# A change to a kernel

A Trainium2 kernel in Tile. Each change is traced through the code before it is run; then its result is given, and at the end why.

## The inputs

From the reference program:

~~~python
D_MODEL = 1024
BATCH = 1
SEQ = 512
DEPTH = 4
CTX_LEN = 256
GRID_W = 64
N_MIXERS = 3
N_CONV_LAYERS = (DEPTH + 2) // N_MIXERS
N_RWKV_LAYERS = (DEPTH + 1) // N_MIXERS
N_ATTN_LAYERS = DEPTH // N_MIXERS
CONV_WIDTH = 31
RWKV_HEAD = 64
RWKV_HEADS = D_MODEL // RWKV_HEAD
DECAY_LORA = 64
ICLR_LORA = 64
ATTN_HEAD = 128
ATTN_Q_HEADS = D_MODEL // 64
ATTN_KV_HEADS = ATTN_Q_HEADS // 2
ATTN_GROUP = ATTN_Q_HEADS // ATTN_KV_HEADS
ATTN_QW = ATTN_Q_HEADS * ATTN_HEAD
ATTN_KVW = ATTN_KV_HEADS * ATTN_HEAD
Q_BLOCK = 128
ROPE_THETA = 10000.0
AXIS_DIM = ATTN_HEAD // 2
NORM_EPS = 1e-6
LN_EPS = 1e-5
GN_EPS = 64e-5
kernel_name = "hybrid_conv_rwkv7_gqa_prefix_dit"
~~~

The reference program's inputs, by name, type and shape:

~~~text
x: float32 [1, 512, 1024]
c: float32 [1, 1024]
ctx: float32 [1, 256, 1024]
c_ctx: float32 [1024]
norm_g: float32 [4, 1024]
mod_w: float32 [4, 1024, 3072]
mod_b: float32 [4, 3072]
conv_w_in: float32 [2, 1024, 3072]
conv_dw: float32 [2, 31, 1024]
conv_db: float32 [2, 1024]
conv_ln_g: float32 [2, 1024]
conv_ln_b: float32 [2, 1024]
conv_w_out: float32 [2, 1024, 1024]
rwkv_mu: float32 [1, 6, 1024]
rwkv_w_r: float32 [1, 1024, 1024]
rwkv_w_k: float32 [1, 1024, 1024]
rwkv_w_v: float32 [1, 1024, 1024]
rwkv_w_g: float32 [1, 1024, 1024]
rwkv_w0: float32 [1, 2, 1024]
rwkv_w1: float32 [1, 2, 1024, 64]
rwkv_w2: float32 [1, 2, 64, 1024]
rwkv_a0: float32 [1, 2, 1024]
rwkv_a1: float32 [1, 2, 1024, 64]
rwkv_a2: float32 [1, 2, 64, 1024]
rwkv_k_k: float32 [1, 1024]
rwkv_k_a: float32 [1, 1024]
rwkv_r_k: float32 [1, 16, 64]
rwkv_ln_g: float32 [1, 1024]
rwkv_ln_b: float32 [1, 1024]
rwkv_w_o: float32 [1, 1024, 1024]
attn_w_in: float32 [1, 1024, 6144]
attn_q_g: float32 [1, 128]
attn_k_g: float32 [1, 128]
attn_w_out: float32 [1, 2048, 1024]
final_g: float32 [1024]
~~~

## The kernel

This version passes the check below. Parts that the changes do not touch are left out, as marked.

~~~python
from contextlib import ExitStack
import numpy as np
import concourse.bass as bass
import concourse.tile as tile
from concourse import mybir
F32 = mybir.dt.float32
F32R = mybir.dt.float32r
AF = mybir.ActivationFunctionType
ALU = mybir.AluOpType
AX = mybir.AxisListType
PSUM = bass.MemoryType.PSUM
DRAM = bass.MemoryType.DRAM
D = 1024
P = 128
NT = D // P
CTX = 256
SEQ = 512
TOK = CTX + SEQ
CW = 31
PAD = CW // 2
DEPTH = 4
C_ID, C_ONE, C_BLK, C_TRI, C_MASK, C_END = 0, 128, 256, 384, 512, 640
def shape_constants():
# ... lines 24 to 30 left out
    c[:, C_MASK:C_MASK + P] = np.tile(m, (2, 1))
# ... lines 32 to 41 left out
class Trunk:
    def __init__(self, tc, I, out, upto=DEPTH, dumps=None):
        self.tc, self.nc, self.I, self.out = tc, tc.nc, I, out
        self.upto, self.dumps = upto, dumps or {}
    marks = None
    def mark(self, label):
        if self.marks is not None:
            self.marks.append((int(self.nc.get_next_instruction_name()[2:]), label))
    def vec(self, name, n=1):
        b = self.vbase[name]
        return self.VT[:, b:b + NT * n]
    def load_vectors(self, ctx):
        nc, tc, I = self.nc, self.tc, self.I
        rows = []
        def add(name, ap, n):
            rows.append((name, ap, n * NT))
# ... lines 58 to 74 left out
        self.VT = self.cp.tile([P, nt * P], F32, name="VT")
        self.vbase = {}
        with tc.tile_pool(name="vr", bufs=1) as vp, tc.tile_pool(name="vps", bufs=2, space=PSUM) as vps:
            VR = vp.tile([P, nt, P], F32, name="VR")
# ... lines 79 to 89 left out
            for t in range(nt):
                ps = vps.tile([P, P], F32, name="vps")
                nc.tensor.transpose(ps, VR[:, t, :], self.ident)
                nc.vector.tensor_copy(self.VT[:, t * P:(t + 1) * P], ps)
    def wload(self, src, kt, cols, lo_eng):
        nc = self.nc
        n = kt * cols
        raw = self.wp.tile([P, 1024], F32, tag="wraw", name="wraw")
        nc.sync.dma_start(raw[:, :n].rearrange("p (k c) -> p k c", c=cols),
                          src.rearrange("(k p) c -> p k c", p=P))
        hi = self.wp.tile([P, 1024], F32R, tag="whi", name="whi")
        nc.scalar.activation(hi[:, :n], raw[:, :n], AF.Copy)
        lo = self.wp.tile([P, 1024], F32R, tag="wlo", name="wlo")
        lo_eng.tensor_tensor(out=lo[:, :n], in0=raw[:, :n], in1=hi.bitcast(F32)[:, :n], op=ALU.subtract)
        return (hi[:, :n].rearrange("p (k c) -> p k c", c=cols),
                lo[:, :n].rearrange("p (k c) -> p k c", c=cols))
    def mm3(self, segs, w, x, kt, m0=0, m=P, k0=0, first=True, last=True):
        nc = self.nc
        (wh, wl), (xh, xl) = w, x
        for k in range(kt):
            for i, (a, b) in enumerate(((wh, xh), (wh, xl), (wl, xh))):
                for ps, ts in segs:
                    nc.tensor.matmul(ps, a[:, k, m0:m0 + m], b[k0 + k][:, ts],
                                     start=first and k == 0 and i == 0,
                                     stop=last and k == kt - 1 and i == 2)
    def modulation(self, i):
# ... lines 116 to 118 left out
        for n in range(6):
            ps = self.ps_s.tile([P, 512], F32, tag="sm", name="mps")
            for h in range(2):
                raw = self.mp.tile([P, 4, 512], F32, tag="mraw", name="mraw")
# ... lines 123 to 128 left out
            row = self.mp.tile([2, 512], F32, tag="mrow", name="mrow")
            nc.vector.tensor_copy(row, ps[0:2, :])
            pt = self.ps_s.tile([P, 512], F32, tag="sm", name="mpt")
# ... lines 132 to 142 left out
    def shift_c(self, i, m, s):
        return self.modT[i][:, m, s:s + 1]
    def gate_c(self, i, m, s):
        return self.modT[i][:, 16 + m, s:s + 1]
    def stat_begin(self, lat_only=False):
        self.stat_ps = self.ps_b.tile([P, 1024], F32, tag="big", name="stat")
        self.stat_segs = [(0, CTX, SEQ)] if lat_only else [(0, CTX, SEQ), (512, 0, CTX)]
    def stat_add(self, m):
        nc = self.nc
        sq = self.tp.tile([P, TOK], F32, tag="sq", name="sq")
        for o, t0, n in self.stat_segs:
            nc.scalar.activation(sq[:, t0:t0 + n], self.xs(m, o // 512), AF.Square)
            nc.tensor.matmul(self.stat_ps[:, o:o + n], self.mean_m, sq[:, t0:t0 + n],
                             start=(m == 0), stop=(m == NT - 1))
    def stat_end(self):
        nc = self.nc
        self.rpool = ExitStack()
        rp = self.rpool.enter_context(self.tc.tile_pool(name="rp", bufs=1, side="right"))
        self.R = R = rp.tile([P, TOK], F32, tag="R", name="R", bufs=1)
        for o, t0, n in self.stat_segs:
            nc.scalar.activation(R[:, t0:t0 + n], self.stat_ps[:, o:o + n], AF.Sqrt, bias=self.eps_n)
            nc.vector.reciprocal(R[:, t0:t0 + n], R[:, t0:t0 + n])
    def segs_of(self, lat_only):
        return [(0, CTX, SEQ)] if lat_only else [(0, CTX, SEQ), (1, 0, CTX)]
    def normed(self, i, R, lat_only):
        nc = self.nc
        out = []
        for m in range(NT):
            hh, hl = self.hhi[:, m, :], self.hlo[:, m, :]
            t = self.tp.tile([P, TOK], F32, tag="t", name="t")
# ... lines 173 to 179 left out
    def conv_layer(self, i, j, lat_only, filler):
        nc, tc, I = self.nc, self.tc, self.I
# ... lines 182 to 195 left out
        with tc.tile_pool(name="cv", bufs=1) as cv, tc.tile_pool(name="cd", bufs=1, space=DRAM) as cd:
            SGD = [cd.tile([P, TOK], F32, name=f"SGD{m}", tag=f"SGD{m}") for m in range(NT)]
            Y = [cv.tile([P, nout], F32, name=f"Y{m}", tag=f"Y{m}") for m in range(NT)]
            hx = self.hx
            for m in range(NT):
                pss = []
                for part in (1, 0, 2):
                    w = self.wload(w_in[:, part * D + m * P: part * D + (m + 1) * P], NT, P, nc.gpsimd)
                    ps = self.ps_b.tile([P, 1024], F32, tag="big", name="cps")
# ... lines 205 to 208 left out
                th = cv.tile([P, 1024], F32, tag="th", name="th")
                nn = 512 + (0 if lat_only else CTX)
                nc.scalar.activation(th[:, :nn], pb[:, :nn], AF.Tanh, scale=0.5)
                yp = cv.tile([P, width], F32, tag="yp", name="yp", bufs=2)
# ... lines 213 to 219 left out
                sg = cv.tile([P, TOK], F32, tag="sg", name="sg", bufs=2)
# ... lines 221 to 227 left out
                a2 = cv.tile([P, nout], F32, tag="a2", name="a2")
                for q in range(npool):
# ... lines 230 to 233 left out
                    else:
                        a3 = cv.tile([P, nout], F32, tag="a3", name="a3")
# ... lines 236 to 245 left out
            pm = self.ps_b.tile([P, 1024], F32, tag="big", name="pm")
            pq = self.ps_b.tile([P, 1024], F32, tag="big", name="pq")
            for m in range(NT):
                sq = self.tp.tile([P, 783], F32, tag="sq", name="sqy")
# ... lines 250 to 258 left out
            mean = cv.tile([P, TOK], F32, tag="a2", name="mean")
            rs = cv.tile([P, TOK], F32, tag="a3", name="rs")
            m2 = self.tp.tile([P, TOK], F32, tag="t", name="m2")
# ... lines 262 to 266 left out
            for m in range(NT):
                z = self.tp.tile([P, TOK], F32, tag="t", name="z")
                sg = cv.tile([P, TOK], F32, tag="sg", name="sg2", bufs=2)
# ... lines 270 to 281 left out
    def out_proj(self, i, w_out, y, segs):
# ... lines 283 to 285 left out
        for m in range(NT):
            w = self.wload(w_out[:, m * P:(m + 1) * P], NT, P, nc.gpsimd)
            ps = self.ps_b.tile([P, 1024], F32, tag="big", name="ops")
# ... lines 289 to 297 left out
    def rwkv_layer(self, i, dr):
        nc, tc, I = self.nc, self.tc, self.I
        keep = lambda n: [dr.tile([P, TOK], F32, name=f"{n}{m}", tag=f"{n}{m}") for m in range(NT)]
        self.dv, self.dbv, self.dg, self.dy = (keep(n) for n in ("dv", "dbv", "dg", "dy"))
        self.dF = [dr.tile([P, 6, TOK], F32, name=f"dF{m}", tag=f"dF{m}") for m in range(NT)]
        self.dvar = dr.tile([2 * NT, TOK], F32, name="dvar", tag="dvar")
# ... lines 304 to 307 left out
        with tc.tile_pool(name="rk", bufs=1) as rk:
            self.T = [rk.tile([P, TOK], F32, name=f"T{d}", tag=f"T{d}") for d in range(2)]
# ... lines 310 to 314 left out
            self.MS = rk.tile([P, 4, NT], F32, name="MS")
# ... lines 316 to 321 left out
            self.KB = rk.tile([P, 2, NT], F32, name="KB")
            nc.vector.tensor_scalar(out=self.KB[:, 0, :], in0=ka, scalar1=-1.0, scalar2=2.0, op0=ALU.mult, op1=ALU.add)
            nc.vector.tensor_scalar(out=self.KB[:, 1, :], in0=ka, scalar1=0.5, scalar2=None, op0=ALU.mult)
            self.a0h = rk.tile([P, 2 * NT], F32, name="a0h")
# ... lines 326 to 336 left out
        with ExitStack() as c3:
            self.open_pools(c3)
            hp = c3.enter_context(tc.tile_pool(name="yp", bufs=1))
            yh = hp.tile([P, NT, TOK], F32R, name="yh")
            yl = hp.tile([P, NT, TOK], F32R, name="yl")
            rs = hp.tile([2 * NT, TOK], F32, name="rs")
# ... lines 343 to 346 left out
            sel = hp.tile([2 * NT, NT, P], F32, name="sel")
            nc.vector.tensor_copy(sel.rearrange("r m (a c) -> r (m a) c", c=64),
                                  self.ident[0:2 * NT, 0:2 * NT].unsqueeze(2).to_broadcast([2 * NT, 2 * NT, 64]))
            for m in range(NT):
                y = self.tp.tile([P, TOK], F32, tag="t", name="yt")
                nc.sync.dma_start(y, self.dy[m])
                g = self.tp.tile([P, 2, TOK], F32, tag="yg", name="yg")
                nc.sync.dma_start(g[:, 0, :], self.dbv[m])
                nc.sync.dma_start(g[:, 1, :], self.dg[m])
                pr = self.ps_b.tile([P, 1024], F32, tag="big", name="pr")
# ... lines 357 to 366 left out
    def rwkv_features(self, i, c1):
        nc, tc, I = self.nc, self.tc, self.I
        hp = c1.enter_context(tc.tile_pool(name="h1", bufs=1))
        self.mark("L1norm")
        W, MB = TOK + 3, 10
        H = [hp.tile([P, W], F32, name=f"H{m}", tag=f"H{m}") for m in range(NT)]
        XX = [hp.tile([P, W - 2], F32, name=f"XX{m}", tag=f"XX{m}") for m in range(NT)]
        segs = [(0, CTX + 1, CTX, SEQ), (1, 0, 0, CTX)]
        for m in range(NT):
# ... lines 376 to 382 left out
            t = self.tp.tile([P, 783], F32, tag="sq", name="nb")
# ... lines 384 to 389 left out
        fp = c1.enter_context(tc.tile_pool(name="f1", bufs=1))
        mu = self.vec("mu", 6)
        class Mix:
            def __init__(mx, n):
                mx.n, mx.h, mx.l = n, [], []
            def step(mx):
# ... lines 396 to 398 left out
                t = self.tp.tile([P, 783], F32, tag="mt", name="mt")
# ... lines 400 to 402 left out
                h = fp.tile([P, W - 2], F32R, tag="mh", name="mh", bufs=MB)
                nc.scalar.activation(h, t, AF.Copy)
                l = fp.tile([P, W - 2], F32R, tag="ml", name="ml", bufs=MB)
# ... lines 406 to 408 left out
            def all(mx):
                for _ in range(NT):
                    mx.step()
                return mx.h, mx.l
        self.mark("L1lora")
        def project(w, x):
            ps = self.ps_b.tile([P, 1024], F32, tag="big", name="pps")
            self.mm3([(ps[:, 0:CTX], slice(0, CTX)), (ps[:, 512:1024], slice(CTX + 1, CTX + 1 + SEQ))], w, x, NT)
            return ps
        psegs = [(0, 0, CTX), (512, CTX, SEQ)]
        def evac(dst, ps, f):
            for o, t0, n in psegs:
                f(dst[:, t0:t0 + n], ps[:, o:o + n], t0, n)
        def lora(x, name):
            wr = self.wp.tile([P, 1024], F32, tag="wraw", name="lraw")
            wv = wr.rearrange("p (k c) -> p k c", c=P)
            for d in range(2):
                nc.sync.dma_start(wv[:, :, 64 * d:64 * d + 64], I[name][0][d].rearrange("(k p) c -> p k c", p=P))
            hi = self.wp.tile([P, 1024], F32R, tag="whi", name="lhi")
            nc.scalar.activation(hi, wr, AF.Copy)
            lo = self.wp.tile([P, 1024], F32R, tag="wlo", name="llo")
            nc.vector.tensor_tensor(out=lo, in0=wr, in1=hi.bitcast(F32), op=ALU.subtract)
            return (hi.rearrange("p (k c) -> p k c", c=P), lo.rearrange("p (k c) -> p k c", c=P)), x
        def wcol(name, m):
            return self.wload(I[name][0][:, m * P:(m + 1) * P], NT, P, nc.vector)
# ... lines 434 to 447 left out
        HA, HB = slice(0, 64), slice(64, 128)
        m1, m4, mk, mv, mr, mg = (Mix(n) for n in (1, 4, 2, 3, 0, 5))
        A2 = fp.tile([P, D], F32, name="A2")
        nc.sync.dma_start(A2, I["rwkv_a2"][0].rearrange("d l c -> (d l) c"))
        AL = fp.tile([P, TOK], F32, name="AL")
# ... lines 453 to 465 left out
        def k_body(m, ps):
            k = self.tp.tile([P, TOK], F32, tag="t", name="k")
            evac(k, ps, lambda d, p, t0, n: nc.scalar.activation(d, p, AF.Copy))
            for n, h in ((1, HA), (0, HB)):
                nc.sync.dma_start(self.dF[m][h, n, :], k[h])
            kp = fp.tile([P, TOK], F32, tag="f0", name="kp", bufs=2)
            nc.gpsimd.tensor_scalar(out=kp, in0=k, scalar1=self.vec("k_k")[:, m:m + 1], scalar2=0.0, op0=ALU.mult, op1=ALU.add)
            sq = self.tp.tile([P, TOK], F32, tag="sq", name="ksq")
            nc.scalar.activation(sq, kp, AF.Square)
            return kp, sq
        def k_post(m, st):
            kp, sq = st
            pn = self.ps_b.tile([P, 1024], F32, tag="big", name="pn")
            rn = fp.tile([P, TOK], F32, tag="f1", name="rn")
            for o, t0, n in psegs:
                nc.tensor.matmul(pn[:, o:o + n], self.blk, sq[:, t0:t0 + n], start=True, stop=True)
                nc.scalar.activation(rn[:, t0:t0 + n], pn[:, o:o + n], AF.Sqrt, bias=self.eps_k)
            nc.vector.reciprocal(rn, rn)
            nc.gpsimd.tensor_tensor(out=kp, in0=kp, in1=rn, op=ALU.mult)
            for n, h in ((0, HA), (1, HB), (2, slice(0, P))):
                nc.sync.dma_start(self.dF[m][h, n, :], kp[h])
        last = phase("L1k", "rwkv_w_k", mk, mv, k_body, k_post, ahead)
        ahead = [wcol("rwkv_w_v", 0), wcol("rwkv_w_v", 1)]
        def v_body(m, ps):
            v = self.tp.tile([P, TOK], F32, tag="t", name="v")
            evac(v, ps, lambda d, p, t0, n: nc.scalar.activation(d, p, AF.Copy))
            nc.sync.dma_start(self.dv[m], v)
            if m == 0:
                last()
        def none(m, st):
            pass
        phase("L1v", "rwkv_w_v", mv, mr, v_body, none, ahead)
        ahead = [wcol("rwkv_w_r", 0), wcol("rwkv_w_r", 1)]
        def r_body(m, ps):
            r = self.tp.tile([P, TOK], F32, tag="t", name="r")
# ... lines 501 to 503 left out
            for d in range(2):
                pa = self.ps_b.tile([P, 1024], F32, tag="big", name="pa")
                w = slice(64 * d, 64 * d + 64)
                t = fp.tile([P, TOK], F32, tag=f"f{d}", name=f"ta{d}", bufs=2 - d)
# ... lines 508 to 513 left out
            k = self.tp.tile([P, TOK], F32, tag="mt2", name="kl")
            for n, h in ((1, HA), (0, HB)):
                nc.sync.dma_start(k[h], self.dF[m][h, n, :])
            q = self.tp.tile([P, TOK], F32, tag="sq", name="q")
            nc.vector.scalar_tensor_tensor(out=q, in0=k, scalar=self.vec("r_k")[:, m:m + 1], in1=r, op0=ALU.mult, op1=ALU.mult)
            u = fp.tile([P, TOK], F32, tag="f2", name="u")
# ... lines 520 to 524 left out
        def r_post(m, q):
            pb = self.ps_b.tile([P, 1024], F32, tag="big", name="pb")
            v = self.tp.tile([P, TOK], F32, tag="mt2", name="vl")
            nc.sync.dma_start(v, self.dv[m])
            bv = fp.tile([P, TOK], F32, tag="f3", name="bv")
            for o, t0, n in psegs:
                nc.tensor.matmul(pb[:, o:o + n], self.blk, q[:, t0:t0 + n], start=True, stop=True)
                nc.vector.tensor_tensor(out=bv[:, t0:t0 + n], in0=pb[:, o:o + n], in1=v[:, t0:t0 + n], op=ALU.mult)
            nc.sync.dma_start(self.dbv[m], bv)
        last2 = phase("L1r", "rwkv_w_r", mr, mg, r_body, r_post, ahead)
        ahead = [wcol("rwkv_w_g", 0), wcol("rwkv_w_g", 1)]
        def g_body(m, ps):
            g = self.tp.tile([P, TOK], F32, tag="t", name="g")
            evac(g, ps, lambda d, p, t0, n: nc.scalar.activation(d, p, AF.Silu))
            nc.sync.dma_start(self.dg[m], g)
            if m == 0:
                last2()
        phase("L1g", "rwkv_w_g", mg, None, g_body, none, ahead)
    def rwkv_scan(self, c2):
        nc, tc = self.nc, self.tc
        C = 64
        HF = 384
        NQ = 6
        EH = -float(np.exp(-0.5))
        tr = c2.enter_context(tc.tile_pool(name="tr", bufs=1))
        sc = c2.enter_context(tc.tile_pool(name="scn", bufs=2))
        ds = c2.enter_context(tc.tile_pool(name="dsc", bufs=2, space=DRAM))
        ps = c2.enter_context(tc.tile_pool(name="pscan", bufs=1, space=PSUM))
        ident = self.ident
        A, B = slice(0, 64), slice(64, 128)
        self.mark("L1scan")
        RW = [sc.tile([P, P], F32, name=f"RW{d}{e}", tag=f"RW{d}{e}", bufs=1) for d in range(2) for e in range(2)]
# ... lines 557 to 560 left out
        ARP = sc.tile([P, NQ, 2 * P], F32, name="ARP", tag="ARP", bufs=1)
        nc.gpsimd.memset(ARP[A, :, P:], 0.0)
        nc.gpsimd.memset(ARP[B, :, 0:P], 0.0)
        V = [sc.tile([P, HF + 2 * C], F32, name=f"V{d}", tag=f"V{d}", bufs=1) for d in range(2)]
# ... lines 565 to 567 left out
        blk2 = sc.tile([P, 2], F32, name="blk2", tag="blk2", bufs=1)
        nc.vector.tensor_copy(blk2, self.blk64[:, ::C])
        def pieces(h, d):
            if d == 0:
                return [(0, h * HF, HF)]
            return [(0, CTX + HF, HF - CTX), (HF - CTX, 0, CTX)] if h == 0 else [(0, CTX, HF)]
        def sm(name, tag="sm", bufs=3):
            return ps.tile([P, 512], F32, tag=tag, name=name, bufs=bufs)
        def aux(name):
            return sm(name, "aux", 1)
        ch = lambda a: a.rearrange("p (q t) -> p q t", t=C)
        def feats(p, h, d, G):
            F = tr.tile([P, 5, HF], F32, tag="F", name="F")
# ... lines 581 to 596 left out
            sg = tr.tile([P, HF], F32, tag="sg", name="sg")
# ... lines 598 to 604 left out
            def slot(s):
                M = tr.tile([P, HF], F32, tag="M", name="M")
                nc.gpsimd.tensor_scalar(out=M, in0=F[:, 4, :], scalar1=self.MS[:, 2 * s + 1, p:p + 1],
                                        scalar2=self.MS[:, 2 * s, p:p + 1], op0=ALU.mult, op1=ALU.add)
                nc.gpsimd.tensor_tensor(out=F[:, s, :], in0=F[:, s, :], in1=M, op=ALU.mult)
            slot(0)
            yield
            Dt = tr.tile([P, NQ, C + 1], F32, tag="Dt", name="Dt")
            iD = tr.tile([P, HF], F32, tag="sg", name="iD")
# ... lines 614 to 618 left out
            G["A", h, d] = Ah = sc.tile([P, NQ, C], F32, tag="A", name="A", bufs=2)
            nc.gpsimd.tensor_tensor(out=Ah, in0=ch(fv[2]), in1=Dt[:, :, 0:C], op=ALU.mult)
            DC = sc.tile([P, NQ], F32, tag="DC", name="DC", bufs=11)
            nc.vector.tensor_copy(DC.unsqueeze(2), Dt[:, :, C:])
            yield
            R = sc.tile([P, NQ, C], F32, tag="R", name="R", bufs=11)
# ... lines 625 to 629 left out
            BK = tr.tile([P, NQ, 2, C], F32, tag="BK", name="BK")
# ... lines 631 to 634 left out
        def grams(p, h, d, G):
            BK = G["BK", h, d]
            GM = sc.tile([P, NQ, 2 * P], F32, tag="GM", name="GM", bufs=10)
            G["GM", h, d] = GM
            pg = {}
            def gram(u):
                if u % 2 == 0:
                    pg[u] = sm("pg").rearrange("p (e c) -> p e c", c=2 * P)
                nc.tensor.matmul(pg[u - u % 2][:, u % 2, :], BK[:, u].rearrange("p s t -> p (s t)"), ARP[:, u, :], start=True, stop=True)
            def mask(u):
                nc.vector.tensor_tensor(out=GM[:, u:u + 2, :].rearrange("p e (a c) -> p (e a) c", c=P),
                                        in0=pg[u].rearrange("p e (a c) -> p (e a) c", c=P),
                                        in1=self.mask.unsqueeze(1).to_broadcast([P, 4, P]), op=ALU.mult)
# ... lines 648 to 655 left out
            yield
            mask(2)
            gram(4)
            yield
            gram(5)
            yield
            BKT = sc.tile([P, NQ, P], F32, tag="BKT", name="BKT", bufs=10)
            G["BKT", h, d] = BKT
            pt = {}
            def turn(u):
                pt[u] = sm("pt").rearrange("p (e c) -> p e c", c=P)
                for e in range(3):
                    nc.tensor.transpose(pt[u][:, e, :], BK[:, u + e].rearrange("p s t -> p (s t)"), ident)
            mask(4)
            u0 = (h * 2 + d) * NQ
            for hd, rows in ((0, A), (1, B)):
                r0, c0 = hd * C, hd * P
                nc.sync.dma_start(G["gw"][hd, u0:u0 + NQ].rearrange("u s t -> s u t"), GM[r0:r0 + 32, :, c0:c0 + C])
                nc.sync.dma_start(G["gn"][hd, u0:u0 + NQ].rearrange("u s t -> s u t"), GM[r0 + 32:r0 + C, :, c0 + 32:c0 + C])
                nc.sync.dma_start(GM[rows, :, c0:c0 + C], G["A", h, d][rows])
            turn(0)
            yield
            nc.scalar.activation(BKT[:, 0:3, :], pt[0][:, 0:3], AF.Copy)
            turn(3)
            yield
            nc.scalar.activation(BKT[:, 3:6, :], pt[3][:, 0:3], AF.Copy)
            yield
        def values(p, h, G):
            VT = sc.tile([P, 2, NQ, P], F32, tag="VT", name="VT", bufs=3)
            G["VT", h] = VT
            pend = None
            for d in range(2):
                if d == 0:
                    dst = V[d][:, C:C + HF]
                else:
                    Vr = tr.tile([P, HF], F32, tag="Vr", name="Vr")
                    dst = Vr
                for o, t0, w in pieces(h, d):
                    nc.sync.dma_start(dst[:, o:o + w], self.dv[p][:, t0:t0 + w])
            yield
            for d in range(2):
                for w0, n in ((0, 4), (4, 3)):
                    pt = aux("pv").rearrange("p (e c) -> p e c", c=P)
                    for e in range(n):
                        w = w0 + e
                        nc.tensor.transpose(pt[:, e, :], V[d][:, w * C:(w + 2) * C], ident)
                    yield
                    na = min(n, NQ - w0)
                    nc.vector.tensor_copy(VT[B, d, w0:w0 + na, 0:C], pt[B, 0:na, 0:C])
                    b0 = 1 if w0 == 0 else 0
                    nc.scalar.activation(VT[A, d, w0 + b0 - 1:w0 + n - 1, C:2 * C], pt[A, b0:n, C:2 * C], AF.Copy)
                    if d == 0 and w0 == 0:
                        nc.scalar.activation(V[1][:, C:C + HF], Vr[:, ::-1], AF.Copy)
                    yield
        def load_inverse(G):
            G["inst"] = inst = tr.tile([P, 32, 32], F32, tag="inst", name="inst")
            for hd in range(2):
                nc.sync.dma_start(inst[hd * 48:hd * 48 + 24], G["gw"][hd][:, :, 0:32])
                nc.sync.dma_start(inst[hd * 48 + 24:hd * 48 + 48], G["gn"][hd])
        def inverse(p, G):
            inst = G["inst"]
            Ti = tr.tile([P, 32, 32], F32, tag="Ti", name="Ti")
            nc.gpsimd.memset(Ti[0:96], 0.0)
            nc.gpsimd.memset(Ti[0:96].rearrange("p a b -> p (a b)")[:, ::33], 1.0)
            Tt = sc.tile([P, 24, C], F32, tag="Tt", name="Tt")
            G["Tt"] = Tt
            for hb in (1, 3):
                nc.gpsimd.memset(Tt[hb * 32:(hb + 1) * 32, :, 0:32], 0.0)
            yield
            for j in range(31):
                n, c = 31 - j, j + 1
                tm = tr.tile([P, 256], F32, tag="tm", name="tm")
                o = tm[0:96, 0:n * c].rearrange("p (a b) -> p a b", b=c)
                nc.vector.tensor_tensor(out=o, in0=inst[0:96, j, j + 1:32].unsqueeze(2).to_broadcast([96, n, c]),
                                        in1=Ti[0:96, j, 0:c].unsqueeze(1).to_broadcast([96, n, c]), op=ALU.mult)
                yield
                nc.vector.tensor_tensor(out=Ti[0:96, j + 1:32, 0:c], in0=Ti[0:96, j + 1:32, 0:c], in1=o, op=ALU.add)
                yield
            nc.vector.tensor_copy(inst[0:96], Ti[0:96].rearrange("p a b -> p b a"))
            td = ds.tile([4, 24, 32, 32], F32, tag="td", name="td")
            ttd = ds.tile([4, 24, 32, 32], F32, tag="ttd", name="ttd")
            nc.sync.dma_start(td.rearrange("a u s t -> (a u) s t"), Ti[0:96])
            nc.sync.dma_start(ttd.rearrange("a u s t -> (a u) s t"), inst[0:96])
            TP = tr.tile([P, 24, 32], F32, tag="TP", name="TP")
            for hb in range(4):
                rows = slice(hb * 32, (hb + 1) * 32)
                if hb % 2 == 0:
                    nc.sync.dma_start(TP[rows], td[hb].rearrange("u s t -> s u t"))
                c0 = (hb % 2) * 32
                nc.sync.dma_start(Tt[rows, :, c0:c0 + 32], ttd[hb].rearrange("u s t -> s u t"))
            G["TP"] = TP
            LO = inst.rearrange("p a b -> p (a b)")[:, 0:24 * 32].rearrange("p (u t) -> p u t", t=32)
            for hd in range(2):
                nc.sync.dma_start(LO[hd * C:hd * C + 32], G["gw"][hd][:, :, 32:C].rearrange("u s t -> s u t"))
            G["LO"] = LO
            yield
        def inverse64(p, G):
            X = TP = G["TP"]
            Tt, LO = G["Tt"], G["LO"]
            px = {}
            def left(g):
                px[g] = aux("px")
                for u in range(12):
                    if u == 6:
                        yield
                    for r0 in (0, 64):
                        nc.tensor.matmul(px[g][r0 + 32:r0 + 64, u * 32:(u + 1) * 32],
                                         LO[r0:r0 + 32, g * 12 + u, :], TP[r0:r0 + 32, g * 12 + u, :],
                                         start=True, stop=True)
            def keep(g):
                for r0 in (32, 96):
                    r = slice(r0, r0 + 32)
                    nc.vector.tensor_copy(X[r, g * 12:g * 12 + 12, :], px[g][r, 0:384].rearrange("p (u c) -> p u c", c=32))
            def right(g):
                for u in range(12):
                    if u == 6:
                        yield
                    for r0 in (0, 64):
                        nc.tensor.matmul(px[g][r0:r0 + 32, u * 32:(u + 1) * 32], X[r0 + 32:r0 + 64, g * 12 + u, :],
                                         Tt[r0 + 32:r0 + 64, g * 12 + u, 32:64], start=True, stop=True)
            def store(g):
                for r0 in (0, 64):
                    r = slice(r0, r0 + 32)
                    nc.scalar.activation(Tt[r, g * 12:g * 12 + 12, 32:64], px[g][r, 0:384].rearrange("p (u c) -> p u c", c=32), AF.Copy)
            for g in range(2):
                yield from left(g)
                yield
                keep(g)
                yield
                yield from right(g)
                yield
                store(g)
                yield
        def scan(p, d, G):
            if d == 0:
                G["O"] = sc.tile([P, TOK], F32, tag="O", name="O")
            O, Tt = G["O"], G["Tt"]
            for i in range(12):
                h, q = divmod(i, NQ)
                VT, GM, R, BKT = (G["VT", h], *(G[n, h, d] for n in ("GM", "R", "BKT")))
                dc = G["DC", h, d][:, q:q + 1]
                hc = lambda hd: slice(hd * C, (hd + 1) * C)
                pc = ps.tile([P, 3, C], F32, tag=f"c{d}", name=f"c{d}")
                pO = ps.tile([P, C], F32, tag=f"o{d}", name=f"o{d}")
# ... lines 800 to 806 left out
                Z = sc.tile([P, C], F32, tag=f"Z{d}", name="Z", bufs=1)
                nc.scalar.activation(Z, pc[:, 0, :], AF.Copy)
                if 0 < i < 11:
                    SD = sc.tile([P, C], F32, tag=f"SD{d}", name="SD", bufs=1)
# ... lines 811 to 827 left out
                if i < 11:
                    h2, q2 = divmod(i + 1, NQ)
                    for hd, own in ((0, A), (1, B)):
                        S = G["VT", h2][own, d, q2, hc(hd)]
# ... lines 832 to 843 left out
        def centre(p, G):
            O = G["O"]
            n = CTX
            pm, sq = {}, {}
            os = [O[:, t * n:(t + 1) * n] for t in range(3)]
            def mean(t):
                pm[t] = aux("gm")
                nc.tensor.matmul(pm[t][:, :n], self.blk64, os[t], start=True, stop=True)
            def take(t):
                nc.vector.tensor_tensor(out=os[t], in0=os[t], in1=pm[t][:, :n], op=ALU.subtract)
            def square(t):
                sq[t] = tr.tile([P, n], F32, tag="osq", name="osq")
                nc.scalar.activation(sq[t], os[t], AF.Square)
            def var(t):
                pm[t] = aux("gv")
                nc.tensor.matmul(pm[t][0:2, :n], blk2, sq[t], start=True, stop=True)
            def keep(t):
                vr = tr.tile([2, n], F32, tag="vr", name="vr")
                nc.scalar.activation(vr, pm[t][0:2, :n], AF.Copy)
                nc.sync.dma_start(self.dvar[2 * p:2 * p + 2, t * n:(t + 1) * n], vr)
            for unit in ((mean, 0), (take, 0), (mean, 1), (take, 1, square, 0), (), (var, 0), (keep, 0, square, 1), (mean, 2),
                         (take, 2), (var, 1), (keep, 1, square, 2), (), (var, 2), (keep, 2)):
                for f, t in zip(unit[::2], unit[1::2]):
                    f(t)
                yield
            nc.sync.dma_start(self.dy[p], O)
            yield
        def named(g, label):
            while True:
                self.mark(label)
                try:
                    v = next(g)
                except StopIteration:
                    return
                yield v
        GS = [{} for _ in range(NT)]
        for p in range(NT):
            GS[p]["gw"] = ds.tile([2, 24, 32, C], F32, tag="gw", name="gw", bufs=3)
            GS[p]["gn"] = ds.tile([2, 24, 32, 32], F32, tag="gn", name="gn", bufs=3)
        quarters = [(p, h, d) for p in range(NT) for h in range(2) for d in range(2)]
        empty = lambda: iter(())
        fg = [named(feats(*q, GS[q[0]]), f"feats{n}") for n, q in enumerate(quarters)]
        gg = [named(grams(*q, GS[q[0]]), f"grams{n}") for n, q in enumerate(quarters)]
        FEATS = {1: 0, 3: 1, 5: 2, 7: 3, 9: 4, 10: 5, 12: 6, 16: 7, 17: 8}
        GRAMS = (2, 4, 6, 8, 10, 12, 13, 14, 15)
        def stream():
            if fg:
                next(fg[0])
            for n in range(-1, len(quarters)):
                for s in range(18):
                    if s == 17:
                        if n + 2 < len(quarters):
                            next(fg[n + 2])
                    else:
                        if s in GRAMS and n >= 0:
                            next(gg[n])
                        if s in FEATS and n + 1 < len(quarters):
                            next(fg[n + 1])
                    yield
        def side(p):
            nxt = 0 <= p + 1 < NT
            G = GS[p + 1] if nxt else None
            early, late = {}, {}
            def run(g, slots, plan):
                for s in slots:
                    plan.setdefault(s, []).append(lambda g=g: next(g, None))
            if nxt:
                iv = named(inverse(p + 1, G), f"inverse{p + 1}")
                late.setdefault(0, []).append(lambda: load_inverse(G))
                run(iv, [3], late)
                for k in range(62):
                    h = 8 + (k * 86) // 62
                    run(iv, [h // 2], early if h % 2 == 0 else late)
                run(iv, [52], late)
                run(named(values(p + 1, 0, G), f"values{p + 1}"), [0] + list(range(24, 32)), late)
                run(named(values(p + 1, 1, G), f"values{p + 1}"), [38] + list(range(46, 54)), late)
                run(named(inverse64(p + 1, G), f"inverse64{p + 1}"), range(60, 72), late)
            if 1 <= p < NT:
                run(named(centre(p - 1, GS[p - 1]), f"centre{p - 1}"), range(8, 24), late)
            for s in range(72):
                for plan in (early, late):
                    for f in plan.get(s, ()):
                        f()
                    yield
        LAG = 6
        with tc.manual_schedule(engines={nc.tensor.engine, nc.vector.engine, nc.scalar.engine, nc.gpsimd.engine}):
            X = stream()
            for _ in range(5 * 18):
                next(X)
            chain = {p: [named(scan(p, d, GS[p]), f"scan{p}") for d in range(2)] for p in range(NT)}
            for p in range(-1, NT + 1):
                Y = side(p)
                for s in range(72 if p < NT else LAG):
                    c = chain.get(p if s >= LAG else p - 1)
                    if c:
                        next(c[s % 2])
                    next(Y)
                    if c:
                        next(c[s % 2])
                    next(X, None)
                    next(Y)
            for _ in named(centre(NT - 1, GS[NT - 1]), f"centre{NT - 1}"):
                pass
    def open_x(self):
        self.xpool = ExitStack()
        self.xcpool = ExitStack()
        xp = self.xpool.enter_context(self.tc.tile_pool(name="xp", bufs=1, side="right"))
        self.xl = [xp.tile([P, SEQ], F32, name=f"xl{m}", tag=f"xl{m}") for m in range(NT)]
        xc = self.xcpool.enter_context(self.tc.tile_pool(name="xcp", bufs=1, side="right"))
        self.xc = [xc.tile([P, CTX], F32, name=f"xc{m}", tag=f"xc{m}") for m in range(NT)]
    def xs(self, m, s):
        return self.xc[m] if s else self.xl[m]
    def open_pools(self, c):
        self.ps_b = c.enter_context(self.tc.tile_pool(name="ps_b", bufs=3, space=PSUM))
        self.ps_s = c.enter_context(self.tc.tile_pool(name="ps_s", bufs=2, space=PSUM))
        self.wp = c.enter_context(self.tc.tile_pool(name="wp", bufs=3))
        self.tp = c.enter_context(self.tc.tile_pool(name="tp", bufs=2))
    def dump_x(self, name, s):
        if name not in self.dumps:
            return
        for m in range(NT):
            self.nc.sync.dma_start(self.dumps[name][m * P:(m + 1) * P, :], self.xs(m, s))
    def build(self, ctx):
        nc, tc, I = self.nc, self.tc, self.I
        self.cp = cp = ctx.enter_context(tc.tile_pool(name="const", bufs=1))
        C = cp.tile([P, C_END], F32, name="C")
        nc.sync.dma_start(C, I["consts"])
        self.ident = C[:, C_ID:C_ID + P]
        self.blk, self.tri, self.mask = C[:, C_BLK:C_BLK + P], C[:, C_TRI:C_TRI + P], C[:, C_MASK:C_MASK + P]
        self.mean_m = cp.tile([P, P], F32, name="mean_m")
        nc.vector.memset(self.mean_m, 1.0 / D)
        self.blk64 = cp.tile([P, P], F32, name="blk64")
        nc.vector.tensor_scalar(out=self.blk64, in0=self.blk, scalar1=1.0 / 64, scalar2=None, op0=ALU.mult)
        eps = cp.tile([P, 4], F32, name="eps")
# ... lines 978 to 980 left out
        self.modT = [cp.tile([P, 24, 2], F32, name=f"modT{i}", tag=f"modT{i}") for i in range(DEPTH)]
        self.gs = [cp.tile([P, NT, 2], F32, name=f"gs{i}", tag=f"gs{i}") for i in range(DEPTH)]
        self.load_vectors(ctx)
        self.sc = cp.tile([P, NT, 2], F32, name="sc")
# ... lines 985 to 990 left out
        with ExitStack() as c0:
            self.open_pools(c0)
            self.mp = c0.enter_context(tc.tile_pool(name="mp", bufs=2))
            hp = c0.enter_context(tc.tile_pool(name="hp", bufs=1))
            self.hhi = hp.tile([P, NT, TOK], F32R, name="hhi")
            self.hlo = hp.tile([P, NT, TOK], F32R, name="hlo")
            self.hx = ([self.hhi[:, m, :] for m in range(NT)], [self.hlo[:, m, :] for m in range(NT)])
            mod0 = self.modulation(0)
            with tc.tile_pool(name="xin", bufs=2) as xin:
                for t in range(TOK // P):
                    xt = xin.tile([P, D], F32, name="xt")
                    src = I["ctx"][0][t * P:(t + 1) * P, :] if t < 2 else I["x"][0][(t - 2) * P:(t - 1) * P, :]
                    nc.sync.dma_start(xt, src)
                    for g in range(2):
                        ps = self.ps_s.tile([P, 512], F32, tag="sm", name="xps")
# ... lines 1006 to 1018 left out
            def fill():
                for i in range(1, DEPTH):
                    yield from self.modulation(i)
# ... lines 1022 to 1026 left out
        with tc.tile_pool(name="dr", bufs=1, space=DRAM) as dr:
# ... lines 1028 to 1036 left out
        with ExitStack() as c3:
            self.open_pools(c3)
            hp = c3.enter_context(tc.tile_pool(name="hp", bufs=1))
            self.hhi = hp.tile([P, NT, TOK], F32R, name="hhi3")
            self.hlo = hp.tile([P, NT, TOK], F32R, name="hlo3")
# ... lines 1042 to 1044 left out
    def final(self, c3):
        nc, tc = self.nc, self.tc
        self.mark("final")
        fp = c3.enter_context(tc.tile_pool(name="fp", bufs=2))
        fg = fp.tile([P, D], F32, name="fg", bufs=1)
        nc.sync.dma_start(fg, self.I["final_g"].rearrange("(a d) -> a d", a=1).partition_broadcast(P).rearrange("p a d -> p (a d)"))
        for t in range(SEQ // P):
            ps = self.ps_b.tile([P, D], F32, tag="big", name="fps")
            for m in range(NT):
                nc.tensor.transpose(ps[:, m * P:(m + 1) * P], self.xl[m][:, t * P:(t + 1) * P], self.ident)
            o = fp.tile([P, D], F32, tag="fo", name="fo")
            ss = fp.tile([P, 2], F32, tag="ss", name="ss")
# ... lines 1057 to 1061 left out
    def attn_layer(self, i):
        nc, tc, I = self.nc, self.tc, self.I
        HD, QW, KVW = 128, 2048, 1024
        SCALE = HD ** -0.5
        w_in, w_out = I["attn_w_in"][0], I["attn_w_out"][0]
        with ExitStack() as c:
            self.ps_b = c.enter_context(tc.tile_pool(name="aps_b", bufs=2, space=PSUM))
            sm = c.enter_context(tc.tile_pool(name="aps_s", bufs=4, space=PSUM))
            hp = c.enter_context(tc.tile_pool(name="ah", bufs=1))
            self.mark("L2norm")
            self.hhi = hp.tile([P, NT, TOK], F32R, name="hhi2")
            self.hlo = hp.tile([P, NT, TOK], F32R, name="hlo2")
            hx = ([self.hhi[:, m, :] for m in range(NT)], [self.hlo[:, m, :] for m in range(NT)])
            with tc.tile_pool(name="atp", bufs=2) as self.tp:
# ... lines 1076 to 1079 left out
            self.wp = c.enter_context(tc.tile_pool(name="awp", bufs=2))
            self.tp = c.enter_context(tc.tile_pool(name="atq", bufs=1))
            cs = c.enter_context(tc.tile_pool(name="acs", bufs=1))
            ap = c.enter_context(tc.tile_pool(name="ap", bufs=1))
            tabs = {}
            with tc.tile_pool(name="agn", bufs=1) as gp:
                rt = gp.tile([P, 2, 4, HD], F32, name="rt")
                for n in range(2):
                    nc.sync.dma_start(rt[:, n], I["rope"][n].rearrange("(t p) d -> p t d", p=P))
                for nm in ("q", "k"):
                    g = cs.tile([P, HD], F32, name=f"g{nm}", tag=f"g{nm}")
                    nc.sync.dma_start(g, I[f"attn_{nm}_g"].partition_broadcast(P).rearrange("p a d -> p (a d)"))
                    sw = gp.tile([P, HD], F32, name=f"sw{nm}", tag=f"sw{nm}")
# ... lines 1093 to 1095 left out
                    for n, gg in ((0, g), (1, sw)):
                        t = cs.tile([P, 4, HD], F32, name=f"tab{nm}{n}", tag=f"tab{nm}{n}")
# ... lines 1098 to 1100 left out
            def project_tok(c0, toks):
                banks = [sm.tile([P, 2, 256], F32, tag="sm", name="pj") for _ in range((len(toks) + 1) // 2)]
# ... lines 1103 to 1113 left out
            def rms_heads(outs, raw, ss):
                for n, (o, t) in enumerate(outs):
                    nc.vector.tensor_copy(raw[:, n, :], o)
                    for hd in range(2):
                        j = ap.tile([P, HD], F32, tag="junk", name="junk", bufs=2)
                        nc.scalar.activation(j, o[:, hd * HD:(hd + 1) * HD], AF.Square, accum_out=ss[:, n, hd:hd + 1])
            def rope_to(raw, ss, n, lt, nm):
# ... lines 1121 to 1128 left out
                t1 = ap.tile([P, 2, HD], F32, tag="t1", name="t1")
                nc.vector.tensor_tensor(out=t1, in0=rv, in1=tabs[nm, 0][:, lt].unsqueeze(1).to_broadcast([P, 2, HD]), op=ALU.mult)
                t2 = ap.tile([P, 2, HD], F32, tag="t2", name="t2")
# ... lines 1132 to 1138 left out
            def split(hi, lo, src):
                nc.scalar.activation(hi, src, AF.Copy)
                nc.vector.tensor_tensor(out=lo, in0=src, in1=hi.bitcast(F32), op=ALU.subtract)
            def rstd(ss, n):
                nc.scalar.activation(ss[:, :n], ss[:, :n], AF.Sqrt, scale=1.0 / HD, bias=self.eps_n)
                nc.vector.reciprocal(ss[:, :n], ss[:, :n])
            for g in range(4):
                self.mark(f"L2kv{g}")
                outs = project_tok(QW + g * 256, range(6))
                rawk = ap.tile([P, 6, 256], F32, tag="rawk", name="rawk")
                ss = ap.tile([P, 6, 2], F32, tag="ssk", name="ssk")
                rms_heads(outs, rawk, ss)
                outs = project_tok(QW + KVW + g * 256, range(6))
                Vh = ap.tile([P, 6, 256], F32R, tag="Vh", name="Vh")
                Vl = ap.tile([P, 6, 256], F32R, tag="Vl", name="Vl")
# ... lines 1154 to 1158 left out
                Kh = ap.tile([P, 2, TOK], F32R, tag="Kh", name="Kh")
                Kl = ap.tile([P, 2, TOK], F32R, tag="Kl", name="Kl")
                for hd in range(2):
                    for t0, n in ((0, 4), (4, 2)):
                        pt = sm.tile([P, 4, P], F32, tag="sm", name="kt")
# ... lines 1164 to 1167 left out
                OGh = ap.tile([P, 4, SEQ], F32R, tag="OGh", name="OGh")
                OGl = ap.tile([P, 4, SEQ], F32R, tag="OGl", name="OGl")
# ... lines 1170 to 1172 left out
                def queries(kv):
                    outs = project_tok(g * 512 + kv * 256, range(2, 6))
                    rawq = ap.tile([P, 4, 256], F32, tag="rawq", name="rawq")
                    ss = ap.tile([P, 4, 2], F32, tag="ssq", name="ssq")
# ... lines 1177 to 1180 left out
                    for hd in range(2):
                        pt = sm.tile([P, 4, P], F32, tag="sm", name="qt")
                        for e in range(4):
                            nc.tensor.transpose(pt[:, e, :], rawq[:, e, hd * HD:(hd + 1) * HD], self.ident)
                        qh = ap.tile([P, SEQ], F32R, tag="qh", name="qh", bufs=2)
                        ql = ap.tile([P, SEQ], F32R, tag="ql", name="ql", bufs=2)
                        split(qh, ql, pt.rearrange("p a b -> p (a b)"))
                        heads[2 * kv + hd] = (qh, ql)
                def scores(n):
# ... lines 1190 to 1192 left out
                    for qt in range(4):
                        qs = slice(qt * P, (qt + 1) * P)
                        ps = self.ps_b.tile([P, 1024], F32, tag="big", name="sps")
# ... lines 1196 to 1198 left out
                        st = ap.tile([P, 4], F32, tag="st", name="st", bufs=4)
                        nc.vector.tensor_reduce(out=st[:, 0:1], in_=ps[:, :TOK], op=ALU.max, axis=AX.X)
                        nc.vector.tensor_scalar(out=st[:, 1:2], in0=st[:, 0:1], scalar1=-SCALE, scalar2=None, op0=ALU.mult)
                        p = ap.tile([P, TOK], F32, tag="P", name="Pm", bufs=4)
# ... lines 1203 to 1207 left out
                def attend(n, Pr):
                    kv = n // 2
                    w = self.wload(w_in[:, QW + 2 * KVW + (g * 4 + n) * HD:QW + 2 * KVW + (g * 4 + n + 1) * HD], NT, HD, nc.gpsimd)
                    pg = sm.tile([P, SEQ], F32, tag="sm", name="pgt")
                    self.mm3([(pg, slice(CTX, TOK))], w, hx, NT)
                    th = ap.tile([P, SEQ], F32, tag="th", name="th")
                    nc.scalar.activation(th, pg, AF.Tanh, scale=0.5)
                    nc.vector.scalar_tensor_tensor(out=th, in0=th, scalar=1.0, in1=pg, op0=ALU.add, op1=ALU.mult)
                    po = sm.tile([P, SEQ], F32, tag="sm", name="po")
                    for kt in range(6):
                        pt = sm.tile([P, 4, P], F32, tag="sm", name="ptp")
                        for qt in range(4):
                            nc.tensor.transpose(pt[:, qt, :], Pr[qt][:, kt * P:(kt + 1) * P], self.ident)
                        ph = ap.tile([P, SEQ], F32R, tag="ph", name="ph", bufs=2)
                        pl = ap.tile([P, SEQ], F32R, tag="pl", name="pl", bufs=2)
# ... lines 1223 to 1226 left out
                    og = ap.tile([P, SEQ], F32, tag="og", name="og")
# ... lines 1228 to 1240 left out
                for m2 in range(0, NT, 2):
                    w = self.wload(w_out[g * 512:(g + 1) * 512, m2 * P:(m2 + 2) * P], 4, 256, nc.gpsimd)
                    for e in range(2):
                        m = m2 + e
                        ps = sm.tile([P, SEQ], F32, tag="sm", name="pop")
# ... lines 1246 to 1252 left out
def trunk(tc, I, out, upto=DEPTH, dumps=None):
    with ExitStack() as ctx:
        t = Trunk(tc, I, out, upto, dumps)
        t.build(ctx)
        t.rpool.close()
        t.xcpool.close()
        t.xpool.close()
_INS = ['x', 'c', 'ctx', 'c_ctx', 'norm_g', 'mod_w', 'mod_b',
# ... lines 1261 to 1265 left out
def kernel(**inputs):
# ... lines 1267 to 1272 left out
    arrays, I = {}, {}
    for name, a in given.items():
        arrays[f"in_{name}_dram"] = a
        I[name] = nc.dram_tensor(f"in_{name}_dram", a.shape, mybir.dt.from_np(a.dtype), kind="ExternalInput").ap()
    out = nc.dram_tensor("out_0_dram", (1, SEQ, D), F32, kind="ExternalOutput").ap()
# ... lines 1278 to 1282 left out
~~~

## The check

Each version is built for the chip and then run in the instruction-level simulator with its race detector on. The run must end, and the outputs must be finite and agree with the reference within bounds. A version can fail by a data race, a semaphore race, a deadlock, NaN or inf, wrong values, a read of memory that it has not written, or a refusal by the build. The simulator fills memory that was never written with NaN and refuses most reads of bytes that still belong to an earlier tile. Tile gives a tile its slot at its first write; tiles of one tag take their slots in the order in which the code first writes them, while other ready work may be reordered; a deadlock over slots is found when the kernel is built.

## Change 1, to the kernel above

~~~diff
--- before.py
+++ after.py
@@ -708,7 +708,7 @@
                         nc.scalar.activation(V[1][:, C:C + HF], Vr[:, ::-1], AF.Copy)
                     yield
         def load_inverse(G):
-            G["inst"] = inst = tr.tile([P, 32, 32], F32, tag="inst", name="inst")
+            G["inst"] = inst = tr.tile([P, 32, 32], F32, tag="inst", name="inst", bufs=2)
             for hd in range(2):
                 nc.sync.dma_start(inst[hd * 48:hd * 48 + 24], G["gw"][hd][:, :, 0:32])
                 nc.sync.dma_start(inst[hd * 48 + 24:hd * 48 + 48], G["gn"][hd])
@@ -917,7 +917,10 @@
                 run(iv, [52], late)
                 run(named(values(p + 1, 0, G), f"values{p + 1}"), [0] + list(range(24, 32)), late)
                 run(named(values(p + 1, 1, G), f"values{p + 1}"), [38] + list(range(46, 54)), late)
-                run(named(inverse64(p + 1, G), f"inverse64{p + 1}"), range(60, 72), late)
+                i64 = G["i64"] = named(inverse64(p + 1, G), f"inverse64{p + 1}")
+                run(i64, range(66, 72), late)
+            if 0 <= p < NT:
+                run(GS[p]["i64"], range(1, 19, 3), late)
             if 1 <= p < NT:
                 run(named(centre(p - 1, GS[p - 1]), f"centre{p - 1}"), range(8, 24), late)
             for s in range(72):
~~~

### Trace

1. The hunks, in order.
   - `load_inverse`: tag `inst` of pool `tr` goes from one slot to two. A tile is 32·32·4 = 4096 bytes per partition.
   - `side`, under `if nxt`: the generator `inverse64(p + 1, G)` is stored as `G["i64"]` and advanced at late slots 66 to 71 only (6 calls, formerly 12 at 60 to 71).
   - `side`, under `0 <= p < NT`: the stored generator is advanced at `range(1, 19, 3)`, that is slots 1, 4, 7, 10, 13, 16. Touched: PSUM tag `aux`, tiles `TP`, `Tt`, and `LO` (a view of `inst`).

2. How do the calls split `inverse64`? Per `g`: `left` yields once at `u == 6`, then after `left`, after `keep`, inside `right`, after `right`, after `store`: 6 yields. Slots 66 to 71 therefore cover g = 0. In the next `side`, g = 1 has the first half of `left` at 1, the second at 4, `keep` at 7, the halves of `right` at 10 and 13, `store` at 16. Six calls, none missing.

3. Does the name exist when read? `side(-1)` sets `GS[0]["i64"]`, and `side(0)` uses it. `side(6)` sets `GS[7]`, and `side(7)` reads it. `side(8)` fails `0 <= p < NT`. Every read has its writer one call earlier.

4. Does the scan need g = 1 too early? g = 1 is u = 12 to 23, and `u0 = (h * 2 + d) * NQ` gives h = 1 for those. Scan p starts at s = 6, with two `next` calls every other s for each d. The 12 chunks spread over 72 positions, so i = 6 falls near s = 42. The `Tt` read itself is left out of `scan`; by this index slot 16 precedes it comfortably.

5. Is `LO` overwritten? At late slot 0 of `side(p)`, `load_inverse` writes the inst of p + 1, while `left(1)` for p reads the inst of p at slots 1 and 4. With `bufs=2` these are different slots. The inst two rounds back had its last `LO` read in the preceding round at slot 4. `TP` of p + 1 is first written at the end of `inverse`, around slots 51 to 52, after the last use of X at 13. Both close.

6. Space: the printed scan, `rk` and constant tiles come near the limit, but `feats`, `load_vectors` and part of `build` are left out, so no total can be formed for the extra 4096 bytes. It remains open as a secondary risk.

7. Who else uses `aux` at slots 1 to 16? `def aux(name): return sm(name, "aux", 1)` gives one slot. `values` takes it at 24 to 31 and 46 to 53; its calls at 0 and 38 issue DMAs only. `centre(p - 1)` is planned at `range(8, 24)` for `1 <= p < NT`, and its first unit `(mean, 0)` does `pm[t] = aux("gm")` followed by a matmul into it.

8. Run `side(1)` by hand. Slot 1: `px[1] = aux("px")` takes the sole slot with the first `left` matmul. Slot 4: the rest of `left`. Slot 7: `keep(1)` reads it. Slot 8: `mean(0)` of `centre(0)` makes its first write to `gm`, under the same tag. Slot 10: `right(1)` writes `px[g][r0:r0 + 32, ...]`, still the old tile. Slot 13: more of the same. Slot 16: `store(1)` reads it on ScalarE.

9. Can `gm` take the slot at 8? A tile is released after all its accessors, so `px[1]` is free only after `store(1)` at 16. That store needs the `right` matmuls of 10 and 13. They are TensorE work, and the loop runs under `tc.manual_schedule(engines={nc.tensor.engine, ...})`, which pins the emitted order on TensorE. The `gm` matmul stands ahead of `right(1)` and waits for a release that `right(1)` and `store(1)` must produce. The cycle closes. The Trainium skill's PSUM page says MATMULs start and complete in program order, so the hardware queue cannot step past it either.

10. Did the old plan avoid this? There `px` lived in 60 to 71, `centre` in 8 to 23, and `values` in its two windows: disjoint. Inside `centre`, each `aux` tile is finished before the next is made. In `side(0)` no `centre` runs, so the first collision is in `side(1)`, and it recurs through `side(7)`.

11. Weighing: the generator handover, the `inst` doubling and the timing of `Tt` hold. The one-slot `aux` cycle in step 9 is certain if the manual order is kept, and it is met while the build allocates slots. A space refusal is only possible. The forecast is a deadlock over the `aux` slot.

Verdict before the run: it deadlocks (chance of passing: 5 in 100).

### Result

The version deadlocked.

~~~text
DeadlockException: Deadlock detected!
Tile Vr_8813 (needed by I-8814, InstDMACopy from kernel.py::694) is waiting for a slot of tag 'Vr' (without tag= or offset=, a tile's tag is its name) of pool 'tr' (bufs=1); all of that tag's slots are held by Vr_8212.
Tile F_8488 (needed by I-8489, InstDMACopy from kernel.py::582) is waiting for a slot of tag 'F' (without tag= or offset=, a tile's tag is its name) of pool 'tr' (bufs=1); all of that tag's slots are held by F_8188.
Tile gm_8321 (needed by I-8322, InstMatmult from kernel.py::851) is waiting for a slot of tag 'aux' of pool 'pscan' (bufs=1); all of that tag's slots are held by px_8227.
If the tiles on a line above must be live at the same time, raise bufs= for their tag or give some of them another tag.
  line 1281, in kernel: with tile.TileContext(nc, schedule_with_timeline_sim=True) as tc:
~~~

## Trying a fix

Step 9 found it: gm_8321 in the message waits for the one slot of `aux`, held by px_8227. The faulty line is `range(1, 19, 3)`. The g = 1 half can end before `centre` starts at slot 8; a second `aux` buffer would instead cost PSUM.

~~~diff
--- before.py
+++ after.py
@@ -921,5 +921,5 @@
                 run(i64, range(66, 72), late)
             if 0 <= p < NT:
-                run(GS[p]["i64"], range(1, 19, 3), late)
+                run(GS[p]["i64"], range(1, 7), late)
             if 1 <= p < NT:
                 run(named(centre(p - 1, GS[p - 1]), f"centre{p - 1}"), range(8, 24), late)
~~~

Six calls remain: `left` at 1 and 2, `keep` at 3, `right` at 4 and 5, `store` at 6. Thus px is finished before `gm` at 8, and `values` takes `aux` only from 24. The g = 1 columns of `Tt` come earlier than in the failing version, well ahead of i = 6. The waits on `Vr` and `F` should go as consequences. Left-out reads of `Tt` and the extra 4096 bytes of `inst` remain smaller risks. Chance of passing: 88 in 100.

The patched version passed the check.

The run confirms that g = 1, finished by slot 6, clears `aux` before `centre`; the patched version was not run on a chip. The patch cures the fault. It keeps the handover and gives up the spacing of three slots. The forecast's remarks on `Tt` reads rested on left-out lines. A second `aux` buffer would find no bank: three `sm`, one `aux` and the four `c{d}`, `o{d}` tiles already fill all eight. No other place needs mending.

## Why change 1 failed

The deciding rule is that a first write which waits for the only slot of its tag holds back the later instructions of its engine in the manual order, so no remaining use of the tile in that slot may be, or depend on, one of those. It comes from `def aux(name): return sm(name, "aux", 1)` and `tc.manual_schedule`. The kernel before the change was protected because `inverse64` ran only at 60 to 71, apart from `centre` and `values`.

On a chip. The build stops while the instructions are being ordered, so no program exists and nothing reaches a chip.

The trace in hindsight. Steps 7 to 9 decided it, and the recounted yields and handover of steps 2 and 3 hold. One number in step 5 is inexact: "around slots 51 to 52" should be 52 alone, since the last loop call is at 46 and nothing of `inverse` runs at 51. It changes nothing.

Step 9 took the kept TensorE order from the name `manual_schedule`; the result agrees with that. The space doubt of step 6 is settled: the patched version passes with `bufs=2` on `inst`. The handover also stands in it, and the last `LO` read now comes at slot 2 instead of 4.

To carry over. When a generator is moved to other slots of a manual schedule, list for every one-slot tag it uses the span from first write to last access, read or write, and check whether another user's first write falls inside it. Where one does, the uses that still follow must not be, or need, instructions that the waiting write's engine runs after it.
